# A change to a kernel

A Trainium2 kernel in raw Bass. Each change is traced through the code before it is run; then its result is given, and at the end why.

## The inputs

From the reference program:

~~~python
D_MODEL = 1024
BATCH = 1
SEQ = 256
DEPTH = 2
F32 = jnp.float32
RMS_EPS = 1e-6
NEG = -1e30
N_ATTN_HEADS = 8
ATTN_HEAD_DIM = 64
ATTN_WIDTH = N_ATTN_HEADS * ATTN_HEAD_DIM
REL_BUCKETS = 32
REL_MAX_DIST = 1024
SSD_HEADS = 24
SSD_HEAD_DIM = 64
SSD_INNER = SSD_HEADS * SSD_HEAD_DIM
SSD_GROUPS = 4
SSD_STATE = 128
SSD_CONV = 4
SSD_CHUNK = 128
SSD_XBC = SSD_INNER + 2 * SSD_GROUPS * SSD_STATE
SWA_KV_HEADS = 2
SWA_WINDOW = 128
SWA_BLOCK = 128
GDN_HEADS = 12
GDN_HEAD_DIM = 128
GDN_INNER = GDN_HEADS * GDN_HEAD_DIM
GDN_CONV = 4
GDN_CHUNK = 64
MOBA_BLOCK = 256
MOBA_TOPK = 3
MOBA_QBLOCK = 128
FFN_DIM = 2816
FFN_CONV = 3
MIX_WIDTH = SSD_INNER + ATTN_WIDTH
AB_SIZES = (SSD_INNER, SSD_XBC, SSD_HEADS, ATTN_WIDTH, SWA_KV_HEADS * ATTN_HEAD_DIM, SWA_KV_HEADS * ATTN_HEAD_DIM)
AB_COLS = sum(AB_SIZES)
AB_SPLITS = tuple(int(v) for v in np.cumsum(AB_SIZES)[:-1])
CD_COLS = sum(CD_SIZES)
CD_SPLITS = tuple(int(v) for v in np.cumsum(CD_SIZES)[:-1])
~~~

The reference program's inputs, by name, type and shape:

~~~text
x: float32 [1, 256, 1024]
c: float32 [1, 1024]
rel_bias: float32 [32, 8]
norm_w: float32 [2, 4, 1024]
ada_w: float32 [2, 1024, 6144]
ada_b: float32 [2, 6144]
ab_w_in: float32 [1, 1024, 4888]
ab_w_out: float32 [1, 2048, 1024]
ssd_conv_w: float32 [1, 4, 2560]
ssd_conv_b: float32 [1, 2560]
ssd_dt_bias: float32 [1, 24]
ssd_a_log: float32 [1, 24]
ssd_d: float32 [1, 24]
ssd_norm_w: float32 [1, 1536]
swa_sinks: float32 [1, 8]
cd_w_in: float32 [1, 1024, 7704]
cd_w_out: float32 [1, 2048, 1024]
gdn_conv_w: float32 [1, 4, 4608]
gdn_dt_bias: float32 [1, 12]
gdn_a_log: float32 [1, 12]
gdn_norm_w: float32 [1, 128]
ffn_w_up: float32 [2, 1024, 5632]
ffn_conv_w: float32 [2, 3, 5632]
ffn_conv_b: float32 [2, 5632]
ffn_w_down: float32 [2, 2816, 1024]
~~~

## The kernel

This version passes the check below. Parts that the changes do not touch are left out, as marked.

~~~python
from contextlib import ExitStack
import numpy as np
import concourse.bass as bass
from concourse import mybir
F32 = mybir.dt.float32
F32R = mybir.dt.float32r
ACT = mybir.ActivationFunctionType
ALU = mybir.AluOpType
AX = mybir.AxisListType
ds = bass.ds
P = 128
D_MODEL, SEQ = 1024, 256
DT = D_MODEL // P
NB = SEQ // P
AH, AD = 8, 64
SSD_H, SSD_P, SSD_G = 24, 64, 4
HPG = SSD_H // SSD_G
GH, GD, GC = 12, 128, 64
# ... lines 19 to 30 left out
PARTS, UNITS = layout()
# ... lines 32 to 85 left out
def build(nc, w_dram, ada_dram, x_dram, prm_dram, row_dram, cst_dram, bucket_dram, rel_dram, scratch, out_dram):
    with ExitStack() as ctx:
        sem = lambda name: ctx.enter_context(nc.semaphore(name))
# ... lines 89 to 100 left out
        KB = 1024
# ... lines 102 to 151 left out
        att_v = sb("att_v", [P, NB, 512], at=at_lo + 8 * KB)
# ... lines 153 to 186 left out
        PB = [ctx.enter_context(nc.psum_tensor(f"proj{i}", [P, 512], F32)) for i in range(4)]
        AB = [ctx.enter_context(nc.psum_tensor(f"acc{i}", [P, 512], F32)) for i in range(4)]
# ... lines 189 to 201 left out
        w_rounded, w_split, w_used = sem("w_rounded"), sem("w_split"), sem("w_used")
        ada_rows_mm, ada_copied = sem("ada_rows_mm"), sem("ada_copied")
        ada_terms, ada_added, mods_read = sem("ada_terms"), sem("ada_added"), sem("mods_read")
# ... lines 205 to 214 left out
        copied = sem("copied")
# ... lines 216 to 218 left out
        s_scored, s_biased, s_max, s_exp, s_norm = (sem(n) for n in ("s_scored", "s_biased", "s_max", "s_exp", "s_norm"))
# ... lines 220 to 227 left out
        q_sqd, q_summed, q_read, k_sqd, k_root, k_scaled = (
            sem(n) for n in ("q_sqd", "q_summed", "q_read", "k_sqd", "k_root", "k_scaled"))
        v_turned, v_copied, k_turned, k_copied = (sem(n) for n in ("v_turned", "v_copied", "k_turned", "k_copied"))
        g_cum_mm, g_cum, g_tail, g_tot = (sem(n) for n in ("gdn_cum_mm", "gdn_cum", "gdn_tail", "gdn_total"))
        g_decay_mm, g_diff, g_decay, g_gram_mm, g_gram = (
# ... lines 233 to 259 left out
        before = {n: max((m for m in freed if m < n and bank_id(m) == bank_id(n)), default=None) for n in freed}
# ... lines 261 to 285 left out
        def S(name, a=0, n=48, p0=0, p1=P):
            names.setdefault(name, len(names))
            assert len(names) <= 34
            return small[p0:p1, names[name], a:a + n]
# ... lines 290 to 295 left out
        last_copy = {q: freed[PARTS[q][0] + PARTS[q][1] - 1][1] for q in ("k0", "v0", "z0", "k1", "v1", "z1")}
        O_BANK = (AB[3], PB[2])
        Y_BANK = (AB[2], AB[3], PB[2])
        POSTS = ("out0", "down0", "out1", "down1")
        G_BANKS = ((PB[0], PB[1]), (PB[1], PB[3]), (PB[0], PB[3]), (PB[1], PB[3]))
        G_ROWS = (g_low, g_low, g_high, g_low)
        ADA_BANK = {"down0": PB[0], "q1": PB[3], "k1": PB[3],
                    "v1": PB[3], "out1": PB[1], "down1": PB[2]}
        ADA_AFTER = {("down0", 20): 68, ("q1", 3): 72,
                     ("k1", 1): 74, ("k1", 3): 76, ("v1", 1): 78, ("down1", 3): 92, ("down1", 4): 94}
# ... lines 306 to 309 left out
            ADA_AFTER["down0", k] = 52 + k - 5
        def k_tail(name, k):
            if name == "out1":
                return not 2 <= k < 14
            count = {"down0": 20}.get(name, 4)
# ... lines 315 to 321 stand in the diff
        block = ctx.enter_context(nc.Block())
        @block.sync
        def _(sp):
            def load_w(n, i=0):
                if n >= 4:
# ... lines 327 to 337 left out
            def stream(n0, end):
                if end - n0 >= 4:
                    with sp.Fori(0, (end - n0) // 4) as i:
                        for j in range(4):
                            load_w(n0 + j, i)
                for n in range(n0 + (end - n0) // 4 * 4, end):
                    load_w(n)
# ... lines 345 to 428 left out
        def _(pe):
# ... lines 430 to 478 left out
            def project(name, some=None, done=0):
                n0 = PARTS[name][0]
                def step(k, i, j):
                    if isinstance(k, int) and k < done:
                        return
                    n = n0 + j
                    if before[n] is not None:
                        s, at, per = freed[before[n]]
                        pe.wait_ge(s, 4 * per * i + at)
                    for a in range(2):
                        pe.wait_ge(w_split, 8 * i + 2 * n + a + 1)
                        hi, lo, _ = w_half(n, a)
                        for q in range(4):
                            t = 4 * a + q
                            for p_, (u, v) in enumerate(((hi, h_hi), (hi, h_lo), (lo, h_hi))):
                                last = mm(banks[n][:, 0:SEQ], u[:, q], v[:, t], t == 0 and p_ == 0, t == 7 and p_ == 2)
                        last.then_inc(w_used, 1)
                    if name[:-1] == "conv" and isinstance(k, int) and k == 1:
                        turn_dt(int(name[-1]))
                    ada_with(name, k)
                if some is None:
                    units(pe, name, step)
                else:
                    for k in some:
                        step(k, 0, k)
            def project_values(some):
                n0, cnt = PARTS["v1"]
                for k in some:
                    if k == 0:
                        for n in (n0, n0 + 1):
                            s, at, _ = freed[before[n]]
                            pe.wait_ge(s, at)
                    for a in range(2):
                        pe.wait_ge(w_split, 2 * (n0 + k) + a + 1)
                        hi, lo, _ = w_half(n0 + k, a)
                        t = 2 * k + a
                        for p_, (u, v) in enumerate(((hi, h_hi), (hi, h_lo), (lo, h_hi))):
                            for b in range(NB):
                                last = mm(V_BANK[b][:, :], v[:, t, b * P:b * P + P], u.rearrange("p a b -> p (a b)"),
                                          t == 0 and p_ == 0, t == 7 and p_ == 2)
                        last.then_inc(w_used, 1)
                    ada_with("v1", k)
            def accumulate(post, some):
                name = POSTS[post]
                n0, cnt = PARTS[name]
                for k in some:
# ... lines 525 to 529 left out
                    for a in range(2):
# ... lines 531 to 539 left out
                        last.then_inc(w_used, 1)
# ... lines 541 to 571 left out
            def bias_tiles(layer):
                pe.wait_ge(hankel_landed, 16 * (layer + 1))
                for q in range(4):
                    last = mm(AB[q][:, :], C("reverse"), hankels[layer][:, 2 * q:2 * q + 2, :])
                last.then_inc(hankel_mm, 1)
            def attention(layer):
                n8 = AH * layer
                pe.wait_ge(bias_ready, layer + 1)
                pe.wait_ge(conv_taps, 3 * (XBC_T + layer * GQ_T))
                pe.wait_ge(copied, last_copy[f"k{layer}"])
                if layer:
                    pe.wait_ge(g_decay, 6)
                for h in range(AH):
                    p0, t = AD * (h % 2), h // 2
                    q_, k_ = att_q[p0:p0 + AD, t], att_k[p0:p0 + AD, t if layer else h // 4]
                    if h >= 3:
                        pe.wait_ge(s_biased, 2 * (n8 + h - 2))
                    mm(AB[h % 3][:, 0:SEQ], q_[:, P:2 * P], k_[:, 0:SEQ])
                    mm(AB[h % 3][:, SEQ:SEQ + P], q_[:, 0:P], k_[:, 0:P]).then_inc(s_scored, 1)
                    if layer == 0 and h == 2:
                        pe.wait_ge(v0_copied, 1)
# ... lines 593 to 613 stand in the diff
                    c0 = AD * (h if layer else h // 4)
                    o, pt = O_BANK[t % 2][p0:p0 + AD], probs_t[:, h % 2]
                    pe.wait_ge(s_copied, n8 + h + 1)
                    if t >= 2:
                        pe.wait_ge(s_ready, 4 * layer + t - 1)
                    mm(o[:, 0:P], att_v[:, 0, c0:c0 + AD], pt[:, 2 * P:3 * P])
                    mm(o[:, P:2 * P], att_v[:, 0, c0:c0 + AD], pt[:, 0:P], True, False)
                    mm(o[:, P:2 * P], att_v[:, 1, c0:c0 + AD], pt[:, P:2 * P], False, True).then_inc(s_out, 1)
                for h in range(AH):
                    pe.wait_ge(s_norm, n8 + h + 1)
                    if h >= 3:
                        pe.wait_ge(s_copied, n8 + h - 2)
# ... lines 626 to 634 stand in the diff
            def ssd_outputs(n):
                b, h0 = n // 6, 4 * (n % 6)
                pe.wait_ge(d_mmat, n + 1)
                if n >= 3:
                    pe.wait_ge(d_y, n - 2)
                for q in range(4):
# ... lines 641 to 647 left out
            def ssd():
# ... lines 649 to 670 left out
                mm(PB[2][:, 48:72], C("ones"), S("da", 0, 24)).then_inc(d_cum_mm, 1)
# ... lines 672 to 723 left out
            def query_lengths(n):
                pe.wait_ge(q_sqd, n + 1)
                for e in range(2):
                    for b in range(NB):
                        col = 96 + b * GH + 2 * n + e
                        for j in range(2):
                            t = slice(b * P + (1 - j) * GC, b * P + (2 - j) * GC)
                            last = mm(PB[3][row_half(j), col:col + 1], q_sq[:, n % 3, e, t], C("ones", 0, 1))
                last.then_inc(q_summed, 1)
# ... lines 733 to 766 left out
            def gram(m):
                for w, rhs in ((0, 12), (1, 0)):
                    for q in range(8):
                        b, h = (8 * m + q) // GH, (8 * m + q) % GH
                        for j in range(2):
                            t = slice(b * P + j * GC, b * P + j * GC + GC)
                            last = mm(GRAM_BANK[2 * m + w][j * GC:j * GC + GC, q * GC:q * GC + GC], conv1[:, 12 + h, t],
                                      conv1[:, rhs + h, t])
                    last.then_inc(g_gram_mm, 1)
            def gdn():
# ... lines 777 to 840 left out
                pe.wait_ge(copied, last_copy["z1"])
# ... lines 842 to 892 left out
            project_first(PARTS["up0"][0], 1)
            project("up0", done=1)
# ... lines 895 to 898 left out
            project_first(PARTS["dt1"][0], 2)
            project("conv1")
            bias_tiles(1)
            pe.wait_ge(conv_taps, 3 * (XBC_T + GQ_T))
            for k in range(4):
                project("q1", some=(k,))
                if k < 2:
                    turn_keys(2 * k)
# ... lines 907 to 931 stand in the diff
            keep_busy(2, "up1", 5)
            turn_x(3, 0, range(4))
            turn_x(3, 1, (0, 1))
            project_first(PARTS["up1"][0], 3)
            project("up1", done=1)
            accumulate(3, range(FT))
        @block.scalar
        def _(act):
            chain = [0]
            def link(ins):
                chain[0] += 1
                ins.then_inc(act_step, 1)
                act.wait_ge(act_step, chain[0])
            def ada_copy(i):
# ... lines 946 to 948 left out
                act.activation(ada_rows[:, i % 2], quad_rows(i), ACT.Copy).then_inc(ada_copied, 1)
            def round_half(n, a, i=0):
# ... lines 951 to 954 left out
                if 2 * n + a >= 4:
                    act.wait_ge(w_used, 8 * i + 2 * n + a - 3)
                hi, _, src = w_half(n, a)
                act.activation(hi, src, ACT.Copy).then_inc(w_rounded, 1)
            def stream(name, before=None, after=None, some=None):
                n0, cnt = PARTS[name]
                def step(k, i, j):
                    n = n0 + j
                    if name in POSTS:
                        if isinstance(k, int) and k == cnt - 1:
                            return
                        round_half(n + 2, 0, i)
                        round_half(n + 2, 1, i)
                        if isinstance(k, int) and k == (11 if cnt == MIX_T else 17):
                            gain_rows(POSTS.index(name))
                        return
                    round_half(n + 2, 0, i)
                    if before is not None:
                        act.wait_ge(w_used, 8 * i + 2 * n + 2)
                        act.nop(nofuse=True)
                        before(k, i, j, banks[n][:, 0:SEQ])
                    round_half(n + 2, 1, i)
                    if after is not None and j:
                        after(k - 1, i, j - 1)
                if some is None:
                    units(act, name, step)
                else:
                    for k in some:
                        step(k, 0, k)
                if after is not None:
                    after(cnt - 1, 0, cnt - 1)
# ... lines 986 to 997 left out
            def up(layer):
                base = 2 * FT * layer
                def first(k, i, j, ps):
                    half, s = j % 2, j // 2 % 2
# ... lines 1002 to 1004 left out
                    act.activation((yv if half else yg)[:, s], ps, ACT.Identity, bias=b, scale=w).then_inc(up_first, 1)
                def finish(k, i, j):
# ... lines 1007 to 1011 left out
                    else:
                        act.wait_ge(prod_done, FT * layer + pair + 1)
                        act.nop(nofuse=True)
                        act.activation(a_hi[:, ds(pair, 1), :], prod[:, s:s + 1], ACT.Copy).then_inc(g_rounded, 1)
                stream(f"up{layer}", first, finish)
            def copy_unit(fn, dst):
                return lambda k, i, j, ps: act.activation(dst(k), ps, fn).then_inc(copied, 1)
            def gain_rows(post):
                act.wait_ge(g_spread, post + 1)
                for a in range(2):
                    act.activation(G_ROWS[post][:, a], G_BANKS[post][a][:, :], ACT.Copy).then_inc(g_copied, 1)
                act.activation(M("root_table", 0, 1), EPS, ACT.Sqrt)
            def post_norm(post):
                end = 2 * sum(PARTS[POSTS[post]])
                def square(a, b):
                    act.activation(y_junk[:, b, a], y_bank(a, b)[:, :], ACT.Square, scale=D_MODEL ** -0.5,
                                   accum_out=M("y_ms", 2 * a + b, 1)).then_inc(y_sqd, 1)
# ... lines 1029 to 1032 left out
                act.wait_ge(w_used, end - 1)
# ... lines 1034 to 1054 left out
            def pre_norm(norm, first_unit):
# ... lines 1056 to 1064 left out
                for k in range(DT):
# ... lines 1066 to 1071 left out
                    else:
                        act.wait_ge(h_scaled, 4 * norm + k // 4 * 2 + k % 2 + 1)
                        act.activation(h_hi[:, k], yr[:, k], ACT.Copy).then_inc(h_rounded, 1)
                if norm == 0:
                    round_half(1, 0)
                    round_half(1, 1)
            def attention(layer):
# ... lines 1079 to 1084 stand in the diff
                                   accum_out=S("prob_sum", 8 + h, 1)).then_inc(s_exp, 1)
                if layer == 0:
                    act.activation(S("sink_exp", 0, 16), S("sink_exp", 0, 16), ACT.Exp).then_inc(s_exp, 1)
                if layer == 0:
                    for i in range(3):
# ... lines 1090 to 1099 stand in the diff
                        act.wait_ge(s_out, n8 + h - 1)
# ... lines 1101 to 1107 stand in the diff
                act.wait_ge(s_out, AH * layer + 2 * t + 2)
                act.activation(a_hi[:, 18 + t], O_BANK[t % 2][:, 0:SEQ], ACT.Copy).then_inc(s_rounded, 1)
            def gates(layer):
                n = 48 if layer == 0 else 24
                heads = (SSD_H, GH)[layer]
                act.wait_ge(gate_abs, layer + 1)
                act.activation(S("e", 0, n), S("abs", 0, n), ACT.Exp, scale=-1.0).then_inc(gate_exp, 1)
                act.activation(S("a", 0, heads), rows[:, ROW[f"a_log{layer}"]:ROW[f"a_log{layer}"] + heads], ACT.Exp).then_inc(gate_exp, 1)
# ... lines 1116 to 1118 left out
            def copy_z(k, i, j, ps):
                act.activation(zs[:, k], ps, ACT.Copy).then_inc(copied, 1)
            def z_to_silu(k, i, j, ps):
                act.activation(zs1[:, k], ps, ACT.Silu).then_inc(copied, 1)
            def silu_z():
                act.wait_ge(copied, last_copy["z0"])
                for g in range(4):
                    act.activation(zs[:, 3 * g:3 * g + 3], zs[:, 3 * g:3 * g + 3], ACT.Silu).then_inc(z_silu, 1)
            def ssd():
                flat = lambda ap: ap.rearrange("p a b -> p (a b)")
                def item(m, dst, width=512):
                    act.wait_ge(d_item_mm, m + 1)
                    act.activation(dst, AB[m % 4][:, 0:width], ACT.Copy).then_inc(d_item, 1)
# ... lines 1132 to 1161 left out
                act.activation(group_rms[:, :], PB[2][:, 0:256], ACT.Sqrt, bias=EPS, scale=1.0 / 384).then_inc(d_root, 1)
                for g in range(SSD_G):
                    stream("out0", some=(2 + g,))
                    act.wait_ge(d_mix, g + 1)
                    act.activation(a_hi[:, 3 * g:3 * g + 3], y_mix[:, 3 * g:3 * g + 3], ACT.Copy).then_inc(d_rounded, 1)
            def square(n):
                if n >= 3:
                    act.wait_ge(q_summed, n - 2)
                act.activation(q_sq[:, n % 3], conv1[:, 2 * n:2 * n + 2], ACT.Square).then_inc(q_sqd, 1)
            def key_squares(n):
                act.wait_ge(k_turned, n + 1)
                if n:
                    act.wait_ge(k_sqd, 4 * n)
                for q in range(4):
                    act.activation(k_junk[:, q], AB[n % 4][:, q * P:q * P + P], ACT.Square,
                                   accum_out=S("k_sum", 4 * n + q, 1)).then_inc(k_sqd, 1)
            def key_root():
                act.wait_ge(k_sqd, 24)
# ... lines 1180 to 1191 left out
            def gdn():
                flat = lambda ap: ap.rearrange("p a b -> p (a b)")
                for lv in range(1, LEVELS):
                    for m in range(3):
                        s8 = slice(8 * m, 8 * m + 8)
                        act.wait_ge(i_y_mm, 3 * lv + m + 1)
                        act.activation(flat(step_y[:, s8]), BANKS[m][:, :], ACT.Copy).then_inc(i_y, 1)
                        if 3 * (lv - 1) + m + 4 < ZT:
                            stream("z1", z_to_silu, some=(3 * (lv - 1) + m + 4,))
                for n, (c, g) in enumerate(SCAN):
# ... lines 1202 to 1208 left out
                    act.activation(o_tok[r, b, 4 * g:4 * g + 4], bank[r, :].rearrange("p (a d) -> p a d", a=4),
                                   ACT.Copy).then_inc(c_o, 1)
# ... lines 1211 to 1213 left out
                for n, (g, b) in enumerate(OUT_STEPS):
# ... lines 1215 to 1217 left out
                    act.activation(a_hi[:, 4 * g:4 * g + 4, b * P:b * P + P], o_t[:, n % 3], ACT.Copy).then_inc(o_rounded, 1)
            def key0(k, i, j, ps):
# ... lines 1220 to 1222 left out
                last.then_inc(copied, 1)
            def values(k, i, j, ps):
                act.activation(v_rows[:, :], ps, ACT.Copy).then_inc(v0_copied, 1)
            def turned_values():
                act.wait_ge(v0_turned, 1)
                act.activation(att_v[:, :, 0:P], banks[PARTS["v0"][0]][:, SEQ:2 * SEQ].rearrange("p (b c) -> p b c", b=NB),
                               ACT.Copy).then_inc(copied, 1)
            def mixer(layer):
                stream(f"dt{layer}", lambda k, i, j, ps: act.activation(dt_rows[:, :], ps, ACT.Copy).then_inc(dt_copied, 1))
                conv(layer)
                for q in range(4):
# ... lines 1234 to 1237 left out
                    last = act.activation(biases[layer][:, 2 * q:2 * q + 2].rearrange("p a b -> p (a b)"), AB[q][:, :], ACT.Copy)
                last.then_inc(bias_ready, 1)
                query = lambda k, i, j, ps: act.activation(att_q[:, j], ps, ACT.Copy, scale=AD ** -0.5).then_inc(copied, 1)
                if layer == 0:
                    stream("q0", query)
                    stream("k0", key0)
                else:
                    act.wait_ge(conv_done, XBC_T + GQ_T)
                    keys = copy_unit(ACT.Copy, lambda k: att_k[:, k])
                    for k in range(4):
                        stream("q1", query, some=(k,))
                        if k == 0:
                            gates(1)
# ... lines 1251 to 1270 stand in the diff
                        decays(2 * k)
                        decays(2 * k + 1)
                        stream("v1", some=(k,))
                if layer == 0:
                    stream("v0", values)
# ... lines 1276 to 1285 left out
            pre_norm(0, PARTS["dt0"][0])
# ... lines 1287 to 1300 left out
        def _(dve):
            chain = [0]
            def link(ins):
                chain[0] += 1
                ins.then_inc(dve_step, 1)
                dve.wait_ge(dve_step, chain[0])
# ... lines 1307 to 1314 left out
            def ada_term(m, k, i=0):
# ... lines 1316 to 1318 left out
                if k == 0:
# ... lines 1320 to 1323 left out
                    dve.tensor_scalar(dst, w, c_, None, ALU.mult).then_inc(ada_terms, 1)
                else:
                    dve.wait_ge(ada_terms, 8 * p + k + 8 * i)
                    dve.scalar_tensor_tensor(dst, w, c_, dst, ALU.mult, ALU.add).then_inc(ada_terms, 1)
            def stream(name, work=None, after=None, some=None):
                n0, cnt = PARTS[name]
                def step(k, i, j):
                    n = n0 + j
                    halves = [lambda a=a: split_half(n + 2, a, i) for a in range(2)]
                    if name in POSTS and isinstance(k, int) and k == cnt - 1:
                        late_gains(name)
                        return
                    if name in ADA_WITH and not k_tail(name, k):
                        if name == "down0":
                            m, t = ADA_WITH[name] + j // 4 * 4, 2 * (j % 4)
                            ada_term(m, t, i)
                            halves.pop(0)()
                            ada_term(m, t + 1, i)
                            halves.pop(0)()
                            return
                        m, t = ADA_WITH[name] + j // 2 * 2 - 2 * (name[:-1] == "out"), 4 * (j % 2)
                        ada_term(m, t, i)
                        halves.pop(0)()
                        ada_term(m, t + 1, i)
                        halves.pop(0)()
                        ada_term(m, t + 2, i)
                        ada_term(m, t + 3, i)
                    if work is not None:
                        work(k, i, j, banks[n][:, 0:SEQ], halves)
                    for half in halves:
                        half()
                    if name == "down1" and isinstance(k, int) and k == 3:
                        read_mods(92, 96, PB[2])
                        make_gain(1, 3, 6)
                    if after is not None and j:
                        after(k - 1, i, j - 1)
                if some is None:
                    units(dve, name, step)
                else:
                    for k in some:
                        step(k, 0, k)
                if after is not None:
                    after(cnt - 1, 0, cnt - 1)
# ... lines 1367 to 1374 left out
            def read_dt(layer):
                heads = (SSD_H, GH)[layer]
# ... lines 1377 to 1394 left out
            def up(layer):
                base = 2 * FT * layer
                def work(k, i, j, ps, halves):
                    half, s = j % 2, j // 2 % 2
# ... lines 1399 to 1415 left out
            def read_mods(a, b, bank):
                dve.wait_ge(ada_added, b)
                m = mods[:, :, :, :].rearrange("p l s k -> p (l s k)")
                dve.tensor_tensor(m[:, a:b], bank[:, a:b], prm[:, PRM["ada_b"] + a:PRM["ada_b"] + b], ALU.add).then_inc(mods_read, 1)
            def make_gain(layer, which, mods_at):
                dve.wait_ge(mods_read, mods_at)
# ... lines 1422 to 1438 left out
            def post_norm(post):
                end = 2 * sum(PARTS[POSTS[post]])
                def scaled(a, b):
                    dve.tensor_tensor(yn[:, b, a], y_bank(a, b)[:, :], G_ROWS[post][:, a], ALU.mult).then_inc(y_scaled, 1)
                def add(b):
# ... lines 1444 to 1446 left out
                    for c in (slice(0, D_MODEL),) if b == 0 else (slice(0, 512), slice(512, D_MODEL)):
                        dve.scalar_tensor_tensor(x[:, b, c], yn[:, b].rearrange("p a c -> p (a c)")[:, c], M("y_inv", b, 1), x[:, b, c],
                                                 ALU.mult, ALU.add).then_inc(x_ready, 1)
                dve.wait_ge(g_copied, 2 * post + 2)
                dve.wait_ge(w_used, end - 1)
# ... lines 1452 to 1456 left out
                dve.wait_ge(w_used, end)
# ... lines 1458 to 1462 left out
                if post < 3:
                    unit_x(post + 1, 0)
                    dve.wait_ge(x_ready, 3 * post + 3)
                    dve.tensor_tensor_reduce(x_junk[:, 1, 512:D_MODEL], x[:, 1, 512:D_MODEL], x[:, 1, 512:D_MODEL], 1.0 / D_MODEL, EPS_COL,
                                             ALU.mult, ALU.add, M("x_part", 0, 1)).then_inc(x_part, 1)
            def unit_x(norm, b):
                dve.wait_ge(x_root, 2 * norm + b + 1)
                link(dve.reciprocal(M("x_inv", b, 1), M("x_rms", b, 1)))
                dve.tensor_scalar(diag[:, b], C("ident"), M("x_inv", b, 1), None, ALU.mult).then_inc(x_diag, 1)
            def pre_norm(norm, first_unit):
# ... lines 1473 to 1477 left out
                def plain(k):
                    dve.wait_ge(x_turned, 4 * norm + k // 2 + 1)
                    dve.tensor_scalar(yr[:, k], acc(k), gain[:, layer, 2 * which, k:k + 1], mods[:, layer, 3 * which, k:k + 1],
                                      ALU.mult, ALU.add).then_inc(h_scaled, 1)
# ... lines 1482 to 1487 left out
                    dve.tensor_tensor(h_lo[:, k], yr[:, k], h_hi[:, k].bitcast(F32), ALU.subtract).then_inc(h_ready, 1)
                for g in (0, 4):
                    plain(g + 2)
                    plain(g + 3)
                    for k in range(g, g + 4):
# ... lines 1493 to 1498 stand in the diff
                    dve.tensor_tensor_reduce(scores[:, h, 0:SEQ], AB[h % 3][:, 0:SEQ], biases[layer][:, h], 1.0, -3e38, ALU.add, ALU.max,
# ... lines 1500 to 1523 stand in the diff
                    systems(2)
                for t in range(4):
                    if layer:
                        stream("z1", some=(t,))
                    dve.wait_ge(s_rounded, 4 * layer + t + 1)
                    dve.tensor_tensor(a_lo[:, 18 + t], O_BANK[t % 2][:, 0:SEQ], a_hi[:, 18 + t].bitcast(F32), ALU.subtract).then_inc(s_ready, 1)
            def gates(layer):
                n, heads = (48, SSD_H) if layer == 0 else (24, GH)
                link(dve.scalar_tensor_tensor(S("abs", 0, n), S("dtx", 0, n), -1.0, S("dtx", 0, n), ALU.mult, ALU.max))
                if layer == 0:
                    link(dve.memset(S("bx", 0, 24), 0.0))
                dve.tensor_scalar(S("relu", 0, n), S("dtx", 0, n), 0.0, None, ALU.max).then_inc(gate_abs, 1)
                dve.wait_ge(gate_exp, 4 * layer + 3)
                link(dve.tensor_scalar(S("u", 0, n), S("e", 0, n), 1.0, None, ALU.add))
                link(dve.tensor_scalar(S("um", 0, n), S("u", 0, n), -1.0, None, ALU.add))
                dve.tensor_scalar(S("be1", 0, 24), S("be", 0, 24), 1.0, None, ALU.add).then_inc(gate_ln, 1)
                link(dve.tensor_tensor(S("um", 0, n), S("e", 0, n), S("um", 0, n), ALU.subtract))
                link(dve.reciprocal(S("ur", 0, n), S("u", 0, n)))
# ... lines 1542 to 1549 left out
                dve.scalar_tensor_tensor(two("da"), two("dt"), -1.0, a_, ALU.mult, ALU.mult).then_inc(gate_ready, 1)
            def ssd():
# ... lines 1552 to 1558 left out
                dve.tensor_tensor(S("tail", 0, 24), PB[2][:, 48:72], S("cum", 0, 24), ALU.subtract).then_inc(d_cum, 1)
# ... lines 1560 to 1562 left out
                dve.tensor_tensor(xd[:, :].rearrange("p (h d) -> p h d", h=24), xs_tok[:, 0].rearrange("p (h d) -> p h d", h=24),
                                  bc(S("tail", 0, 24).rearrange("p (h d) -> p h d", d=1), P, 24, 64), ALU.mult).then_inc(d_xd, 1)
# ... lines 1565 to 1604 left out
                for g in range(SSD_G):
                    t = slice(3 * g, 3 * g + 3)
                    dve.wait_ge(z_silu, g + 1)
                    dve.tensor_tensor(y_ssd[:, t], y_ssd[:, t], zs[:, t], ALU.mult).then_inc(d_gated, 1)
                stream("out0", some=(0,))
                dve.wait_ge(d_root, 1)
                dve.reciprocal(group_inv[:, :], group_rms[:, :]).then_inc(d_inv, 1)
                stream("out0", some=(1,))
                for g in range(SSD_G):
                    dve.wait_ge(d_spread, g // 2 + 1)
                    for k in range(3 * g, 3 * g + 3):
                        last = dve.scalar_tensor_tensor(y_mix[:, k], y_ssd[:, k], prm[:, PRM["ssd_norm"] + k:PRM["ssd_norm"] + k + 1],
                                                        PB[g // 2][:, (g % 2) * SEQ:(g % 2 + 1) * SEQ], ALU.mult, ALU.mult)
# ... lines 1618 to 1625 left out
            three = lambda bank: bank[:, :].rearrange("p (a d) -> p a d", a=8)
            def decay_sums():
                dve.wait_ge(g_cum_mm, 1)
                link(dve.tensor_copy(S("cum", 0, 24), PB[2][:, 0:24]))
                for j in range(2):
                    dve.tensor_copy(S(f"tot{j}", 0, 24), PB[2][:, 48 + 24 * j:72 + 24 * j])
# ... lines 1632 to 1638 stand in the diff
            def scaled_beta():
                dve.wait_ge(k_sqd, 24)
                link(dve.tensor_scalar(S("k_inv", 0, 24), S("k_sum", 0, 24), EPS_COL, None, ALU.add))
                link(dve.reciprocal(S("k_inv", 0, 24), S("k_inv", 0, 24)))
                link(dve.tensor_tensor(S("beta", 0, 24), S("beta", 0, 24), S("k_inv", 0, 24), ALU.mult))
            def value_tiles(n):
# ... lines 1645 to 1647 left out
                dve.tensor_tensor(v_tok[:, b, h:h + 4], AB[(n + 2) % 4][:, :].rearrange("p (a d) -> p a d", a=4),
                                  stack(S("k_len", 4 * n, 4), GD), ALU.mult).then_inc(v_copied, 1)
            def decays(n):
                keep = bc(C("keep_chunk", 0, GC).rearrange("p (a d) -> p a d", a=1), P, 4, GC)
                dve.wait_ge(g_decay_mm, n + 1)
                ps = AB[n % 4][:, :].rearrange("p (a d) -> p a d", a=4)
# ... lines 1654 to 1658 left out
            def query_lengths():
                dve.wait_ge(q_summed, 6)
                dve.tensor_scalar(S("o_eps", 0, 24), PB[3][:, 96:120], EPS_COL, EPS_COL * GD, ALU.add, ALU.mult).then_inc(q_read, 1)
            def off_blocks(lv, m):
                s8 = slice(8 * m, 8 * m + 8)
                mask = bc(C("level", lv * GC, GC).rearrange("p (a d) -> p a d", a=1), P, 8, GC)
                dve.tensor_tensor(off[:, s8], sys_t[:, s8], mask, ALU.mult).then_inc(i_off, 1)
            def systems(m):
                ident = bc(C("ident_chunk", 0, GC).rearrange("p (a d) -> p a d", a=1), P, 8, GC)
                s8 = slice(8 * m, 8 * m + 8)
                dve.wait_ge(g_gram_mm, 2 * m + 1)
                dve.wait_ge(g_decay, min(6, 2 * m + 2))
                link(dve.tensor_tensor(sys_t[:, s8], three(GRAM_BANK[2 * m]), dec[:, s8], ALU.mult))
                link(dve.tensor_tensor(sys_t[:, s8], sys_t[:, s8], stack(S("beta", 8 * m, 8), GC), ALU.mult))
                dve.sem_inc(g_gram, 1)
                dve.wait_ge(g_gram_mm, 2 * m + 2)
                dve.tensor_tensor(attn_t[:, s8], three(GRAM_BANK[2 * m + 1]), dec[:, s8], ALU.mult).then_inc(g_gram, 1)
                off_blocks(0, m)
                dve.wait_ge(i_off, m + 1)
                dve.tensor_tensor(inv_t[:, s8], ident, off[:, s8], ALU.subtract)
            def gdn():
                ident = bc(C("ident_chunk", 0, GC).rearrange("p (a d) -> p a d", a=1), P, 8, GC)
                def scale_chunks(first, b):
                    t = conv1[:, first:first + GH, b * P:b * P + P]
                    dve.tensor_tensor(t, t, egc[:, b * GH:b * GH + GH], ALU.mult).then_inc(g_scaled, 1)
# ... lines 1684 to 1717 left out
                def values(n):
# ... lines 1719 to 1721 left out
                    dve.tensor_tensor(v_new[r, c % 2, g], BANKS[2 + n % 2][r, :].rearrange("p (a d) -> p a d", a=4),
                                      stack(S("beta", b * GH + 4 * g, 4, r.start, r.stop), GD), ALU.mult).then_inc(c_vnew, 1)
# ... lines 1724 to 1755 left out
                def scale(n):
                    g, b = OUT_STEPS[n]
                    o = o_tok[:, b, 4 * g:4 * g + 4]
                    dve.tensor_tensor(o, o, stack(S("o_inv", b * GH + 4 * g, 4), GD), ALU.mult).then_inc(o_scaled, 1)
                dve.wait_ge(o_sqd, 48)
                dve.scalar_tensor_tensor(S("o_rms", 0, 24), S("o_rms", 0, 24), 1.0 / GD, S("o_eps", 0, 24), ALU.mult, ALU.add).then_inc(o_ms, 1)
# ... lines 1762 to 1764 left out
                dve.wait_ge(copied, last_copy["z1"])
# ... lines 1766 to 1768 left out
                for n, (g, b) in enumerate(OUT_STEPS):
# ... lines 1770 to 1776 left out
                    dve.scalar_tensor_tensor(o_t[:, n % 3], PB[1 + n % 3][:, :].rearrange("p (a t) -> p a t", a=4),
                                             prm[:, PRM["gdn_norm"]:PRM["gdn_norm"] + 1],
                                             zs1[:, 4 * g:4 * g + 4, b * P:b * P + P], ALU.mult, ALU.mult).then_inc(o_mixed, 1)
# ... lines 1780 to 1782 left out
            def mixer(layer):
# ... lines 1784 to 1787 left out
                    stream("q0")
                if layer:
                    for k in range(4):
                        stream("q1", some=(k,))
                        if k == 0:
# ... lines 1793 to 1799 stand in the diff
                        stream("k1", some=(k,))
                        if k == 0:
                            keys(4)
                            keys(5)
                            scaled_beta()
# ... lines 1805 to 1807 left out
                    for k in range(3):
                        decays(2 * k)
                        decays(2 * k + 1)
                        stream("v1", some=(k,))
                    read_mods(72, 80, PB[3])
                    query_lengths()
# ... lines 1814 to 1829 left out
            dve.tensor_copy(prm[:, 512:PRM_G * P], PB[1][:, 0:PRM_G * P - 512]).then_inc(prm_ready, 1)
# ... lines 1831 to 1881 left out
        both = np.stack([unit_columns(w, 0, FT), unit_columns(w, FT * P, FT)], axis=2)
# ... lines 1883 to 1907 left out
~~~

## The check

Each version is built for the chip and then run in the instruction-level simulator with its race detector on. The run must end, and the outputs must be finite and agree with the reference within bounds. A version can fail by a data race, a semaphore race, a deadlock, NaN or inf, wrong values, a read of memory that it has not written, or a refusal by the build. The simulator fills memory that was never written with NaN and refuses most reads of bytes that still belong to an earlier tile. The race detector takes semaphore waits and drains, with what follows from them, as order. Queue order serves between TensorE's matmuls and transposes, except in the row-tile case below; on another engine it does not order a compute instruction's write after an earlier compute instruction's read, whatever the distance. It also counts as data races, when nothing orders them, two engines on one PSUM bank and 32-partition quadrant, reads included; two matmuls from different row tiles of one tiling mode into one bank and quadrant; and two Pool instructions in which different Q7 cores both read or both write the same 16 partitions, the cores being counted from each operand's start partition. A wait on an engine's compute instruction covers its earlier compute instructions. Most reads of SBUF or PSUM bytes last written under another tensor's name are refused, padding included.

## Change 1, to the kernel above

~~~diff
--- before.py
+++ after.py
@@ -315,7 +315,7 @@
             return k >= count if isinstance(k, int) else count <= 4
         V_BANK = (PB[0], PB[1])
         OUT_STEPS = [(g, b) for g in range(GH // 4) for b in range(NB)]
-        GRAM_BANK = (AB[0], AB[1], AB[2], AB[3], PB[0], PB[3])
+        GRAM_BANK = (AB[0], AB[1], AB[3], PB[3], PB[0], PB[3])
         SCAN_O = (PB[1], AB[0], AB[1])
         row_half = lambda c: slice(c % 2 * GC, c % 2 * GC + GC)
         SCAN = [(c, g) for c in range(SEQ // GC) for g in range(GH // 4)]
@@ -593,21 +593,20 @@
                         for b in range(NB):
                             last = pe.transpose(banks[PARTS["v0"][0]][:, SEQ + b * P:SEQ + b * P + P], v_rows[:, b * P:b * P + P], C("ident"))
                         last.then_inc(v0_turned, 1)
+                    elif layer and h == 2:
+                        project_values((3,))
                 if layer == 0:
                     for i in range(3):
                         ada_quad(4 + i)
                         project("z0", some=(i,))
                         ada_turn(4 + i)
                 else:
-                    project_values((3,))
                     pe.wait_ge(s_biased, 32)
                     gram(0)
+                    pe.wait_ge(q_read, 1)
                     gram(1)
-                    pe.wait_ge(mods_read, 4)
-                    pe.wait_ge(q_read, 1)
-                    pe.wait_ge(copied, last_copy["v1"])
-                    gram(2)
-                    pe.wait_ge(g_gram, 4)
+                    project("z1", some=(0,))
+                    pe.wait_ge(g_gram, 2)
                 pe.wait_ge(copied, last_copy[f"v{layer}"])
                 def values(h):
                     p0, t = AD * (h % 2), h // 2
@@ -626,9 +625,14 @@
                     for b in range(3):
                         last = pe.transpose(AB[h % 3][:, b * P:b * P + P], scores[:, h, b * P:b * P + P], C("ident"))
                     last.then_inc(s_turned, 1)
+                    if layer and h == 1:
+                        pe.wait_ge(g_gram, 3)
                     if h:
                         values(h - 1)
-                    if layer and h % 2:
+                    if layer and h == 1:
+                        pe.wait_ge(g_gram, 4)
+                        gram(2)
+                    if layer and h in (3, 5, 7):
                         project("z1", some=(h // 2,))
                 values(AH - 1)
                 pe.wait_ge(s_ready, 4 * (layer + 1))
@@ -907,25 +911,24 @@
                     turn_keys(2 * k + 1)
                 elif k == 2:
                     decay_sums()
-                    query_lengths(0)
-                    query_lengths(1)
                 else:
                     turn_keys(4)
                     turn_keys(5)
-                    query_lengths(2)
-                    query_lengths(3)
             for k in range(4):
                 project("k1", some=(k,))
-                if k == 0:
-                    query_lengths(4)
-                    query_lengths(5)
-                else:
+                if k == 1:
+                    for n in range(3):
+                        query_lengths(n)
+                if k:
                     turn_values(2 * k - 2)
                     turn_values(2 * k - 1)
             for k in range(3):
                 decays(2 * k)
                 decays(2 * k + 1)
                 project_values((k,))
+                if k == 1:
+                    for n in range(3, 6):
+                        query_lengths(n)
             attention(1)
             gdn()
             accumulate(2, range(4, MIX_T))
@@ -1079,6 +1082,12 @@
                 n8 = AH * layer
                 act.wait_ge(s_max, layer + 1)
                 for h in range(AH):
+                    if layer and h == 4:
+                        stream("v1", some=(3,))
+                        act.wait_ge(w_used, 2 * (PARTS["v1"][0] + 4))
+                        for b in range(NB):
+                            act.activation(att_v[:, b], V_BANK[b][:, :], ACT.Copy).then_inc(copied, 2)
+                        act.wait_ge(s_max, 3)
                     act.activation(scores[:, h, 0:SEQ], scores[:, h, 0:SEQ], ACT.Exp, bias=S("neg_max", h, 1),
                                    accum_out=S("prob_sum", h, 1)).then_inc(s_exp, 1)
                     act.activation(scores[:, h, SEQ:384], scores[:, h, SEQ:384], ACT.Exp, bias=S("neg_max", 8 + h, 1),
@@ -1090,10 +1099,7 @@
                         ada_copy(4 + i)
                         stream("z0", copy_z, some=(i,))
                 else:
-                    stream("v1", some=(3,))
-                    act.wait_ge(w_used, 2 * (PARTS["v1"][0] + 4))
-                    for b in range(NB):
-                        act.activation(att_v[:, b], V_BANK[b][:, :], ACT.Copy).then_inc(copied, 2)
+                    stream("z1", z_to_silu, some=(0,))
                 for h in range(AH):
                     act.wait_ge(s_turned, n8 + h + 1)
                     if h >= 2:
@@ -1101,7 +1107,7 @@
                     act.activation(probs_t[:, h % 2], AB[h % 3][:, 0:384], ACT.Copy).then_inc(s_copied, 1)
                     if h % 2 == 1 and h >= 3:
                         attention_out(layer, h // 2 - 1)
-                    if layer and h % 2:
+                    if layer and h in (3, 5, 7):
                         stream("z1", z_to_silu, some=(h // 2,))
                 attention_out(layer, 3)
             def attention_out(layer, t):
@@ -1251,20 +1257,20 @@
                         if k < 2:
                             key_squares(2 * k)
                             key_squares(2 * k + 1)
-                        if k == 1:
-                            square(0)
                         elif k == 2:
                             tails()
-                            square(1)
-                            square(2)
-                        elif k == 3:
+                        else:
                             key_squares(4)
                             key_squares(5)
-                            square(3)
                     for k in range(4):
                         stream("k1", keys, some=(k,))
                         if k == 0:
                             key_root()
+                            for n in range(3):
+                                square(n)
+                        elif k == 2:
+                            square(3)
+                        elif k == 3:
                             square(4)
                             square(5)
                     for k in range(3):
@@ -1493,6 +1499,7 @@
                         rest(k)
             def attention(layer):
                 n8 = AH * layer
+                heads = lambda ap, half: ap.rearrange("p (a b) -> p a b", a=2)[:, :, 4 * half:4 * half + 4]
                 dve.wait_ge(bias_ready, layer + 1)
                 for h in range(AH):
                     dve.wait_ge(s_scored, n8 + h + 1)
@@ -1500,24 +1507,32 @@
                                              S("max", h, 1)).then_inc(s_biased, 1)
                     dve.tensor_tensor_reduce(scores[:, h, SEQ:384], AB[h % 3][:, SEQ:384], biases[layer][:, h, P:SEQ], 1.0, -3e38, ALU.add, ALU.max,
                                              S("max", 8 + h, 1)).then_inc(s_biased, 1)
+                    if layer and h % 4 == 3:
+                        dve.wait_ge(s_biased, 2 * (n8 + h + 1))
+                        dve.tensor_scalar(heads(S("neg_max", 0, 16), h // 4), heads(S("max", 0, 16), h // 4), -1.0, None, ALU.mult).then_inc(s_max, 1)
                 dve.wait_ge(s_biased, 2 * (n8 + AH))
                 sink = bc(rows[:, ROW["sinks"]:ROW["sinks"] + 8].rearrange("p (a b) -> p a b", a=1), P, 2, 8)
                 two = lambda t: S(t, 0, 16).rearrange("p (a b) -> p a b", a=2)
                 if layer == 0:
                     link(dve.tensor_tensor(two("max"), two("max"), sink, ALU.max))
                     dve.tensor_tensor(two("sink_exp"), sink, two("max"), ALU.subtract)
-                dve.tensor_scalar(S("neg_max", 0, 16), S("max", 0, 16), -1.0, None, ALU.mult).then_inc(s_max, 1)
                 if layer == 0:
+                    dve.tensor_scalar(S("neg_max", 0, 16), S("max", 0, 16), -1.0, None, ALU.mult).then_inc(s_max, 1)
                     stream("z0", some=(0, 1, 2))
                 else:
+                    systems(0)
                     stream("v1", some=(3,))
-                    systems(0)
-                    systems(1)
-                dve.wait_ge(s_exp, 17 if layer == 0 else 17 + 16)
+                dve.wait_ge(s_exp, 17 if layer == 0 else 17 + 8)
                 if layer == 0:
                     link(dve.tensor_tensor(S("prob_sum", 0, 16), S("prob_sum", 0, 16), S("sink_exp", 0, 16), ALU.add))
-                link(dve.reciprocal(S("inv_sum", 0, 16), S("prob_sum", 0, 16)))
+                if layer == 0:
+                    link(dve.reciprocal(S("inv_sum", 0, 16), S("prob_sum", 0, 16)))
                 for h in range(AH):
+                    if layer and h == 4:
+                        systems(1)
+                        dve.wait_ge(s_exp, 17 + 16)
+                    if layer and h % 4 == 0:
+                        link(dve.reciprocal(heads(S("inv_sum", 0, 16), h // 4), heads(S("prob_sum", 0, 16), h // 4)))
                     dve.tensor_scalar(scores[:, h, 0:SEQ], scores[:, h, 0:SEQ], S("inv_sum", h, 1), None, ALU.mult)
                     dve.tensor_scalar(scores[:, h, SEQ:384], scores[:, h, SEQ:384], S("inv_sum", 8 + h, 1), None, ALU.mult).then_inc(s_norm, 1)
                 if layer:
@@ -1632,7 +1647,7 @@
                 dve.tensor_tensor(S("tail", 0, 24), PB[2][:, 24:48], S("cum", 0, 24), ALU.subtract).then_inc(g_cum, 1)
             def keys(n):
                 dve.wait_ge(g_tail, 1)
-                dve.wait_ge(k_turned, n + 1)
+                dve.wait_ge(k_sqd, 4 * n + 4)
                 b, h = 4 * n // GH, 4 * n % GH
                 dve.tensor_tensor(k_tok[:, b, h:h + 4], AB[n % 4][:, :].rearrange("p (a d) -> p a d", a=4),
                                   stack(S("tail", 4 * n, 4), GD), ALU.mult).then_inc(k_copied, 1)
@@ -1793,7 +1808,6 @@
                             gates(1)
                         elif k == 2:
                             decay_sums()
-                        elif k == 3:
                             for n in range(4):
                                 keys(n)
                     for k in range(4):
~~~

### Trace

1. The hunks in order.
 - `GRAM_BANK` becomes (AB0, AB1, AB3, PB3, PB0, PB3).
 - PE attention: `project_values((3,))` moves to h == 2 of scoring. `gram(1)` follows `q_read`, and `mods_read` goes. z1 unit 0 comes early, and `g_gram` 4 becomes 2.
 - PE transpose loop: at h == 1 it gains `g_gram` 3, `g_gram` 4 and `gram(2)`. z1 units 1 to 3 stay at h = 3, 5, 7.
 - PE mixer: `query_lengths` 0–2 go after k1 unit 1, and 3–5 after v1 unit 1 (PB3).
 - ACT attention: v1 unit 3 and the `att_v` copies move to h == 4 of the exps. z1 unit 0 moves before the probability copies.
 - ACT mixer: `square` calls move.
 - DVE attention: `s_max` is raised per half, reciprocals are per half, and `systems(1)` moves to h == 4.
 - `keys` waits on `k_sqd`, and keys 0–3 move to q1 unit 2.

2. GRAM_BANK, `gram(0)`: it writes AB0 and AB1 after `pe.wait_ge(s_biased, 32)`, so every DVE read of the scores is complete. Can transposes h = 0, 1 overwrite AB0 and AB1 too early? `systems(0)` raises `g_gram` to 1 after its linked read of AB0 and to 2 with the `attn_t` read of AB1. PE waits for 2 before the loop. Closed. AB2 is no longer a gram bank; transpose h = 2 only follows the scores.

3. `gram(1)`: AB3 was last used by `decays`; `pe.wait_ge(g_decay, 6)` at the head of attention covers it. `values(0)` writes O_BANK[0] = AB3 at h = 1, behind `g_gram` 3, which is `systems(1)`'s `sem_inc` after its linked AB3 read. PB3 was last read by DVE in `read_mods(72, 80, PB3)` and then `query_lengths`, whose increment is `q_read`. The wait on `q_read` covers the earlier `read_mods`, so removing `mods_read` 4 loses nothing.

4. `gram(2)`: PB3 is rewritten after `g_gram` 4, raised by `systems(1)`'s read of PB3. PB0 is V_BANK[0], read by ACT's first copy; `pe.wait_ge(copied, last_copy[f"v{layer}"])` precedes the loop. `systems(2)` waits for `g_gram_mm` 5 and 6 after all norms, as its counts require.

5. `project("z1", some=(0,))` now stands before that `copied` wait. Could it overwrite a V_BANK still being read? `project` waits on `freed[before[n]]`, the previous user of the bank. The copies add 2 each, four in all, matching four v1 units. A predecessor at v1 unit 2 or 3 needs both copies (+3 or +4 exceeds the first +2). A predecessor at unit 1 would need only +2. The bank list is left out; `project_values` naming only n0 and n0 + 1 for two banks fits alternation, and no printed line shows the bad mapping. This is a residual risk.

6. z1 unit 0's weights: stream steps split unit n + 2, so v1 unit 3 is split at v1 unit 1 and z1 unit 0 at v1 unit 2, both before attention. z1 unit 1 is split in DVE's `stream("v1", some=(3,))`, after ACT rounds it at h == 4. z1 unit 2 is split at DVE t = 0, and PE takes it at h = 5. No step needs a later one.

7. Does attention deadlock? DVE scores heads 0–3 and raises `s_max` to 2 (layer 0 gave 1), then heads 4–7 raise it to 3. ACT runs four exps on 2, then needs `w_used` for v1 unit 3. PE issued that after h = 2, with no wait on ACT beyond the earlier rounding. ACT copies to `att_v`, raises `copied`, waits for `s_max` 3 and finishes. PE needs `s_biased` 32, `q_read`, ACT's copies, then `g_gram` 2. DVE's `systems(0)` needs only `gram(0)`. DVE next waits for `s_exp` 25: layer 0 gave 16 + 1 and four heads give 8. `systems(1)` needs `gram(1)`, which PE issues before its norm waits, though after nothing DVE still owes. PE at h = 1 waits for `g_gram` 3 while DVE, past norms 0–3, runs `systems(1)` without PE's help. Then 33 = 17 + 16. The chain is acyclic.

8. The `heads` views: `S(..., 0, 16)` as 2 × 8, sliced 4·half to 4·half + 4, gives columns 0–3 and 8–11, then 4–7 and 12–15. `s_biased` 24 and 32 order the maxima before `neg_max`. ACT reads half 0 while DVE writes half 1: disjoint bytes. `prob_sum` and `inv_sum` divide alike, and each reciprocal is linked before its readers. The Trainium skill's page on VectorE warns that DRAIN does not make a same-engine scalar read safe; `link` supplies the semaphore here. Every `scores[:, h]` exp is covered by 25 or 33.

9. `att_v` is written while heads 4–7 are still scored. It starts at `at_lo + 8 * KB`, is 4 KiB, and is a separate tensor from the q and k operands; the left-out allocations show no conflict in the printed lines. `zs1[:, 0]` is written after ACT has `s_max` 3 and the z1 `w_used`.

10. `square` against `query_lengths`: squares 0–2 come at k1 unit 0 and fill three slots. PE sums them after k1 unit 1 (`q_sqd` 3). `square(3)` after ACT's k1 unit 2 needs `q_summed` 1; squares 4 and 5 need 2 and 3. PE's 3–5 need `q_sqd` 6, raised at k1 unit 3. No circle. Slot reuse: `square(n)` waits for n − 2, exactly the sum of n − 3.

11. PB3 between PE's late sums and DVE's `read_mods(72, 80, PB3)`: `ada_added` 80 may precede `query_lengths` 3–5, so can PE write while DVE reads? DVE first runs `decays(4)` and `decays(5)`, waiting for `g_decay_mm` 5 and 6. PE issues those matmuls at k = 2, after the sums at k = 1. The TensorE page of the Trainium skill says matmuls complete in program order, and a wait covers earlier instructions. Closed, on one engine's order and a real semaphore.

12. `keys(n)` waits for `k_sqd` 4n + 4, which ACT raises after squaring all four blocks of tile n, so ACT and DVE do not share AB[n % 4] at once. For n = 0–3 the need is 16, raised by ACT's q1 unit 1; n = 5 needs 24, raised at q1 unit 3. `g_tail` comes from ACT's `tails()` at q1 unit 2, after DVE's `decay_sums`. `turn_keys(4)` can only gain from earlier keys. The `if k < 2 / elif / else` chain still parses and calls key_squares 4 and 5 once.

13. No closed step leaves a fault. The riskiest new access is z1 unit 0 projected while `att_v` copies may be in flight, ordered by `pe.wait_ge(s, 4 * per * i + at)`. Next is PB3, closed by `dve.wait_ge(g_decay_mm, n + 1)`. Left-out aliasing of `q_sq`, now live longer, is the other remainder. The forecast is that it passes.

Verdict before the run: it passes the check (chance of passing: 77 in 100).

### Result

The version passed the check. It also gave the right result on a Trainium2 chip.

## Why change 1 passed

A near version failed with a data race:

~~~text
PsumBankConflict: PSUM bank conflict (core 0): DVE READ(acc2) and the earlier Activation READ(acc2) both use PSUM bank 6, partitions 0-31, and nothing orders them: the earlier instruction is Activation instruction #738 and engine DVE is only synchronized with Activation instructions through #732.
Prior Instruction I-8127 : ACT Activation out=[dt.float32@k_junk_125_set+384:[[512, 128], [1, 128]], dt.float32@small_61_set+635:[[1632, 128], [1, 1]]] in=[dt.float32@acc2_set+384:[[512, 128], [1, 128]], 0, 1, 0] func=ActivationFunctionType.Square  update:S[k_sqd]++1
[cut]
~~~

From that version to this one:

~~~diff
--- before.py
+++ after.py
@@ -1255,11 +1255,9 @@
                         if k == 0:
                             gates(1)
-                        elif k == 1:
-                            key_squares(0)
-                            key_squares(1)
+                        if k < 2:
+                            key_squares(2 * k)
+                            key_squares(2 * k + 1)
                         elif k == 2:
                             tails()
-                            key_squares(2)
-                            key_squares(3)
                         else:
                             key_squares(4)
@@ -1650,5 +1648,5 @@
             def keys(n):
                 dve.wait_ge(g_tail, 1)
-                dve.wait_ge(k_turned, n + 1)
+                dve.wait_ge(k_sqd, 4 * n + 4)
                 b, h = 4 * n // GH, 4 * n % GH
                 dve.tensor_tensor(k_tok[:, b, h:h + 4], AB[n % 4][:, :].rearrange("p (a d) -> p a d", a=4),
~~~

The weak place is DVE's `keys(n)`, moved from q1 unit 3 to q1 unit 2. It reads `AB[n % 4]`, the bank that ACT's `key_squares(n)` also reads, and the check's rule counts two engines on one PSUM bank and quadrant as a race, reads included. The Trainium skill's PSUM page states the same for the hardware.

`dve.wait_ge(k_sqd, 4 * n + 4)` keeps them apart. Each `key_squares` raises `k_sqd` four times, so tile 2 needs 12 and tile 3 needs 16. ACT runs tiles 0 to 3 at q1 units 0 and 1 and so reaches 16 before `tails()` at unit 2. Nothing circular is added, since PE turns those four tiles at units 0 and 1 too.

The near version waited only for `g_tail` and `k_turned`, and ran `key_squares(2)` and `key_squares(3)` after `tails()`. `k_turned` shows that PE wrote the bank, not that ACT finished reading it. A wait on `g_tail`, likely raised in `tails()`, does not reach later ACT work.

The message fits: ACT #738 is a Square on acc2 at offset 384, raising `k_sqd`, while DVE is synchronized only through #732. 635 is 13 × 48 + 11, so the `k_sum` column is 11: tile 2, block 3. The DVE reader is likely `keys(2)`.

The trace in hindsight. The forecast was right. Step 12 decided it: it tied the new `k_sqd` wait to the shared `AB[n % 4]` and counted 16 at q1 unit 1 and 24 at q1 unit 3; both recount correctly. Step 13 ranked other accesses as riskiest, while the near version broke at step 12's place. Step 5 rested on the left-out bank list, step 9 on left-out allocations, and step 13 left the aliasing of `q_sq` open; the simulator pass settles these for the check. The right result on the chip is a separate run.

To carry over. When a PSUM read is moved earlier on one engine, check that its wait covers the other engine's last read of the same bank, not merely the write that filled it or an increment issued before that read.
